# A change to a kernel

A Trainium2 kernel in Tile for eight cores. Each change is traced through the code before it is run; then its result is given, and at the end why.

## The inputs

From the reference program:

~~~python
D_MODEL = 1024
BATCH = 1
SEQ = 256
DEPTH = 1
CHUNK = 64
N_META = 16
EPS = 1e-6
DN_HEADS = 8
DN_HEAD_DIM = 128
DN_QK = DN_HEADS * DN_HEAD_DIM
DN_V = DN_HEADS * DN_HEAD_DIM
CONV_WIDTH = 4
GLA_HEADS = 4
GLA_KEY_DIM = 128
GLA_VAL_DIM = 256
GLA_QK = GLA_HEADS * GLA_KEY_DIM
GLA_V = GLA_HEADS * GLA_VAL_DIM
GLA_RANK = 16
GLA_TAU = 16.0
N_GROUPS = 8
EXPERTS_PER_GROUP = 8
N_EXPERTS = N_GROUPS * EXPERTS_PER_GROUP
TOP_K = 2
D_EXPERT = 512
MOE_BLOCK = 256
IN_SPLITS = (DN_QK, DN_QK, DN_V, DN_V, DN_HEADS, DN_HEADS,
             GLA_QK, GLA_QK, GLA_V, GLA_V, GLA_RANK, D_MODEL, D_MODEL)
D_IN = sum(IN_SPLITS)
kernel_name = 'streaming_hybrid_deltanet_gla_hmoe'
_drawn_inputs = setup_float32
def setup_float32(seed: int = 0) -> dict:
    key = jax.random.key(0)
    ks = jax.random.split(key, 24)
    def nrm(k, shape, scale):
        return jax.random.normal(k, shape, jnp.float32) * scale
    def gain(k, shape):
        return 1.0 + 0.05 * jax.random.normal(k, shape, jnp.float32)
    dt = jnp.exp(jax.random.uniform(ks[5], (DEPTH, DN_HEADS), jnp.float32,
                                    minval=float(np.log(1e-3)), maxval=float(np.log(1e-1))))
    return {
        'x': nrm(ks[0], (BATCH, SEQ, D_MODEL), 1.0),
        'meta_tokens': nrm(ks[1], (N_META, D_MODEL), 1.0),
        'norm_mix': gain(ks[2], (DEPTH, D_MODEL)),
        'w_in': nrm(ks[3], (DEPTH, D_MODEL, D_IN), D_MODEL ** -0.5),
        'conv_dn': nrm(ks[4], (DEPTH, CONV_WIDTH, DN_QK * 2 + DN_V), CONV_WIDTH ** -0.5),
        'a_log': jnp.log(jax.random.uniform(ks[6], (DEPTH, DN_HEADS), jnp.float32, minval=1.0, maxval=16.0)),
        'dt_bias': dt + jnp.log(-jnp.expm1(-dt)),
        'norm_head_dn': gain(ks[7], (DEPTH, DN_HEAD_DIM)),
        'w_proj_dn': nrm(ks[8], (DEPTH, DN_V, D_MODEL), DN_V ** -0.5),
        'w_alpha': nrm(ks[9], (DEPTH, GLA_RANK, GLA_QK), GLA_RANK ** -0.5),
        'b_alpha': nrm(ks[10], (DEPTH, GLA_QK), 0.1),
        'norm_head_gla': gain(ks[11], (DEPTH, GLA_VAL_DIM)),
        'w_proj_gla': nrm(ks[12], (DEPTH, GLA_V, D_MODEL), GLA_V ** -0.5),
        'w_out': nrm(ks[13], (DEPTH, D_MODEL, D_MODEL), D_MODEL ** -0.5),
        'norm_ffn': gain(ks[14], (DEPTH, D_MODEL)),
        'w_group': nrm(ks[15], (DEPTH, D_MODEL, N_GROUPS), D_MODEL ** -0.5),
        'b_group': nrm(ks[16], (DEPTH, N_GROUPS), 0.01),
        'w_router': nrm(ks[17], (DEPTH, D_MODEL, N_EXPERTS), D_MODEL ** -0.5),
        'b_router': nrm(ks[18], (DEPTH, N_EXPERTS), 0.01),
        'w1': nrm(ks[19], (DEPTH, N_EXPERTS, D_MODEL, D_EXPERT), D_MODEL ** -0.5),
        'w3': nrm(ks[20], (DEPTH, N_EXPERTS, D_MODEL, D_EXPERT), D_MODEL ** -0.5),
        'w2': nrm(ks[21], (DEPTH, N_EXPERTS, D_EXPERT, D_MODEL), D_EXPERT ** -0.5),
        'norm_final': gain(ks[22], (D_MODEL,)),
    }
def setup_float32(seed=0):
    import zlib
    import numpy as np
    out = dict(_drawn_inputs(seed))
    spreads = {}
    factors = {'b_group': 5.026, 'b_router': 13.187, 'norm_head_gla': 2.69}
    for name, (base, spread) in spreads.items():
        noise = np.random.default_rng([zlib.crc32(name.encode()), seed]).standard_normal(out[name].shape)
        drawn = base * np.exp(spread * noise) if base else spread * noise
        out[name] = __import__('jax').numpy.asarray(drawn.astype(out[name].dtype))
    for name, factor in factors.items():
        out[name] = (out[name] * factor).astype(out[name].dtype)
    return out
def setup_inputs():
    return {k: jnp.asarray(v).astype(jnp.bfloat16) for k, v in setup_float32(0).items()}
~~~

## The kernel

This version passes the check below. Parts that the changes do not touch are left out, as marked.

~~~python
import numpy as np
from concourse import bass, mybir
F32 = mybir.dt.float32
BF = mybir.dt.bfloat16
HF = mybir.dt.float16
U32 = mybir.dt.uint32
I32 = mybir.dt.int32
AF = mybir.ActivationFunctionType
OP = mybir.AluOpType
AX = mybir.AxisListType
ALLC = ("core_a", "core_b", "hbm")
D = 1024
EPS = 1e-6
CAP = 64
GROUPS = [list(range(8))]
DUMP = None
def input_shard_spec():
    return {
        "a_log": (None, ALLC),
        "dt_bias": (None, ALLC),
        "w_alpha": (None, None, ("core_a", "core_b")),
        "b_alpha": (None, ("core_a", "core_b")),
# ... lines 23 to 33 left out
ARENA_BYTES = 194 * 1024
class Arena:
    def __init__(self, pool, size):
        self.pool, self.holes, self.held = pool, [(0, size)], {}
    def tile(self, shape, dt, name, top=False):
        n = mybir.dt.size(dt)
        for d in shape[1:]:
            n *= d
        n = -(-n // 32) * 32
        holes = list(enumerate(self.holes))
        for i, (o, sz) in holes[::-1] if top else holes:
            if sz >= n:
                if top:
                    self.holes[i:i + 1] = [(o, sz - n)] if sz > n else []
                    o = o + sz - n
                else:
                    self.holes[i:i + 1] = [(o + n, sz - n)] if sz > n else []
                t = self.pool.tile(shape, dt, name=name, offset=o)
                assert name not in self.held, name
                self.held[name] = (o, n)
                return t
        raise ValueError("arena full: %s %d %s" % (name, n, self.holes))
    def free(self, *names):
        for nm in names:
            self.holes.append(self.held.pop(nm))
        self.holes.sort()
        merged = []
        for o, n in self.holes:
            if merged and merged[-1][0] + merged[-1][1] == o:
                merged[-1] = (merged[-1][0], merged[-1][1] + n)
            else:
                merged.append((o, n))
        self.holes = merged
    def room(self, n):
        return any(sz >= n for _, sz in self.holes)
def kernel(tc, ins, outs):
    import contextlib
    nc = tc.nc
    V, S, G, T = nc.vector, nc.scalar, nc.gpsimd, nc.tensor
    out = outs[0]
    sq = nc.sync
    L = 272
    OFF = [0, 16, 144]
    NN = [16, 128, 128]
    es = contextlib.ExitStack()
    with es:
        cp = es.enter_context(tc.tile_pool(name="const", bufs=1))
        mp = Arena(es.enter_context(tc.tile_pool(name="arena", bufs=1)), ARENA_BYTES)
        banks = es.enter_context(contextlib.ExitStack())
        ps = [banks.enter_context(tc.tile_pool(name="ps", bufs=8, space=bass.MemoryType.PSUM))]
        def bank(dt=F32):
            return ps[-1].tile([128, 512 if dt == F32 else 1024], dt, tag="b", name="bk")
        def nosync(inst, *after):
            for a in after:
                tc.add_manual_dep(inst.ins, a.ins.name, mybir.DependencyInfo(mybir.DependencyClass.NoSync, mybir.DependencyReason.DATA), reason="issue order")
            return inst
        S.preload_act_table_set("natural_log_exp_and_others")
        x_t = mp.tile([128, 2, D], BF, name="x_t")
        x_m = mp.tile([16, D], BF, name="x_m")
# ... lines 93 to 95 left out
        S.dma_start(out=x_m[:], in_=ins["meta_tokens"][:, :])
        rwa = cp.tile([8, 128], BF, name="rwa")
        rwc = cp.tile([12, 128], BF, name="rwc")
        S.dma_start(out=rwa[0:8, :], in_=ins["norm_mix"][0, :].rearrange("(k p) -> k p", p=128))
        w_p = mp.tile([128, 8, 256], BF, name="w_p")
        def wproj(q, lo_, nm):
            return q.dma_start(out=w_p[lo_:lo_ + 64], in_=ins[nm][0].rearrange("(h q r) c -> q h (r c)", h=8, r=2))
        wproj(S, 0, "w_proj_dn")
        ci = mp.tile([128, 128], I32, name="ci")
        ri_ = mp.tile([128, 128], I32, name="ri_")
# ... lines 106 to 110 left out
        W = {}
        flight = []
        def paced(dma, nq=2, ahead=4):
            end = flight[-1][1] if flight else 0
            done = [d for d, e_ in flight if e_ <= end - ahead]
            if done:
                tc.add_manual_dep(dma.ins, done[-1].ins.name, mybir.DependencyInfo(mybir.DependencyClass.Sync, mybir.DependencyReason.DATA), reason="pacing")
            flight.append((dma, end + nq))
        def late(inst):
            return tc.keep_in_program_order(inst)
        def wload(name, off, n):
            w = mp.tile([128, 8, n], BF, name="w_" + name)
            paced(sq.dma_start(out=w[:], in_=ins["w_in"][0, :, bass.ds(off, n)].rearrange("(k p) c -> p k c", p=128)))
            W[name] = w
# ... lines 125 to 136 left out
        w_o = mp.tile([128, 8, 128], BF, name="w_o")
        paced(sq.dma_start(out=w_o[:], in_=ins["w_out"][0].rearrange("(p k) c -> p k c", p=128)))
        x_s = mp.tile([128, 2, 128], BF, name="x_s")
        w_ab = mp.tile([128, 8, 2], BF, name="w_ab")
        w_16 = mp.tile([128, 8, 16], BF, name="w_16")
        w_al = cp.tile([16, 128], BF, name="w_al")
        rwb = cp.tile([12, 128], BF, name="rwb")
        row = cp.tile([1, 1042], BF, name="row")
        w_r = cp.tile([128, 72], BF, name="w_r")
        b_r = cp.tile([128, 18], F32, name="b_r")
        g_fin = cp.tile([128, 512], BF, name="g_fin")
        pidc = cp.tile([128, 1], F32, name="pidc")
        ranks = nc.inline_tensor(np.arange(8, dtype=np.float32)[:, None], name="ranks")
        w_lr = mp.tile([128, 8, 16], BF, name="w_lr")
# ... lines 151 to 174 left out
        def stream(limit=96, reserve=0, after=None):
            while todo and limit:
                nm, e, q0 = todo[0]
                if (nm, e) not in we:
                    if not mp.room(8192 + reserve):
                        break
                    we[nm, e] = mp.tile([128, 8, 512] if nm != "w2" else [128, 4, D], BF, name="%s_%d" % (nm, e), top=True)
# ... lines 182 to 196 left out
                if after is not None:
                    tc.add_manual_dep(dma.ins, after.ins.name, mybir.DependencyInfo(mybir.DependencyClass.Sync, mybir.DependencyReason.DATA), reason="behind the exchange")
# ... lines 199 to 202 left out
        ENG = mybir.EngineType
        ms = tc.manual_schedule(engines={ENG.PE, ENG.Activation, ENG.DVE, ENG.Pool})
        ms.__enter__()
        epsc = cp.tile([128, 1], F32, name="epsc")
        V.memset(epsc[:], EPS)
        onesb = cp.tile([128, 128], BF, name="onesb")
        V.memset(onesb[:], 1.0)
        idh = cp.tile([128, 128], HF, name="idh")
        V.tensor_tensor(idh[:], ci[:], ri_[:], OP.is_equal)
        idb = cp.tile([128, 128], BF, name="idb")
        V.tensor_copy(idb[:], idh[:])
        C = {"ui": cp.tile([128, 128], F32, name="f_ui")}
        V.tensor_tensor(C["ui"][:], ci[:], ri_[:], OP.is_ge)
        Cb = {n: cp.tile([128, 128], BF, name="b_" + n) for n in ("ui", "gm")}
# ... lines 217 to 219 left out
        xo = mp.tile([128, 128], I32, name="xo")
        V.tensor_tensor(xo[:], ci[:], ri_[:], OP.bitwise_xor)
        below = mp.tile([128, 128], F32, name="below")
# ... lines 223 to 225 left out
        levT = mp.tile([128, 128], F32, name="levT")
        V.tensor_copy(levT[:], xo[:])
        lm = cp.tile([128, 7, 128], BF, name="lm")
        usb = cp.tile([128, 128], BF, name="usb")
        V.tensor_tensor(usb[:], ci[:], ri_[:], OP.is_gt)
        iof = cp.tile([128, 64], F32, name="iof")
        G.iota(iof[:], [[1, 64]], base=0, channel_multiplier=0, allow_small_or_imprecise_dtypes=True)
        slot = cp.tile([128, 8], F32, name="slot")
        G.iota(slot[0:64, :], [[CAP, 8]], base=0, channel_multiplier=1, allow_small_or_imprecise_dtypes=True)
        G.iota(slot[64:128, :], [[CAP, 8]], base=0, channel_multiplier=1, allow_small_or_imprecise_dtypes=True)
        def exp_(o, i, **kw):
            return S.activation(o, i, AF.Exp, **kw)
        def ln1p_(o, i):
            return S.activation(o, i, AF.Ln, bias=1.0)
        def sigmoid_(o, i):
            exp_(o, i, scale=-1.0)
            ln1p_(o, o)
            exp_(o, o, scale=-1.0)
        def rsqrt_(o, i, scale, n=128):
            S.activation(o, i, AF.Ln, scale=scale, bias=epsc[:n, :])
            return exp_(o, o, scale=-0.5)
        XT = [x_m[:, :], x_t[:, 0, :], x_t[:, 1, :]]
        junk = cp.tile([128, D], BF, name="junk")
        hT = mp.tile([128, 8, L], HF, name="hT")
        xn = mp.tile([128, 3, D], HF, name="xn")
        st = mp.tile([128, 3, 2], F32, name="st")
        jkm = mp.tile([16, D], BF, name="jkm")
        V.scalar_tensor_tensor(jkm[:], XT[0], 1.0, XT[0], OP.mult, OP.mult, accum_out=st[0:16, 0, 0:1])
        for t in (1, 2, 0):
            n = NN[t]
            if t:
                S.activation(junk[:n, :], XT[t], AF.Square, accum_out=st[:n, t, 0:1])
            rsqrt_(st[:n, t, 1:2], st[:n, t, 0:1], 1.0 / D, n)
            V.tensor_scalar(xn[:n, t, :], XT[t], st[:n, t, 1:2], None, OP.mult)
        def warm(n):
            pw0 = bank()
            for _ in range(n):
                T.matmul(pw0[:], onesb[:], onesb[:].unsqueeze(1).to_broadcast([128, 4, 128]), start=True, stop=True)
        warm(10)
        cola = cp.tile([128, 20], F32, name="cola")
# ... lines 266 to 285 left out
        def projT(w, m=128, lo=0):
            p = bank()
            for k in range(8):
                T.matmul(p[0:m, 0:L - lo], w[:, k, 0:m], hT[:, k, lo:L], start=(k == 0), stop=(k == 7))
            return p
        def ft(name, n=L, dt=F32):
            return mp.tile([128, n], dt, name=name)
# ... lines 293 to 300 left out
        CS = {"q": 0, "k": 1, "v": 2}
        def evac0(nm, p):
            S.copy(xc[nm][:, 3:], p[:, 0:L])
        def evac1(nm, p):
            S.activation(y[nm][:], p[:, 0:L], AF.Copy, scale=cwf[:, CS[nm], 3:4])
        def conv(nm):
            for j in range(3):
                V.scalar_tensor_tensor(y[nm][:], xc[nm][:, j:j + L], cwf[:, CS[nm], j:j + 1], y[nm][:], OP.mult, OP.add)
        def sig_steps(o, i):
            return [lambda: exp_(o, i, scale=-1.0), lambda: ln1p_(o, o), lambda: exp_(o, o, scale=-1.0)]
        def ssq(nm):
            p = bank()
            T.matmul(p[:, 0:L], onesb[:], sqq[nm][:], start=True, stop=True)
            return p
        ab = mp.tile([128, 3, 2], F32, name="ab")
        V.memset(ab[:], 0.0)
        gcc = mp.tile([128, 3], F32, name="gcc")
        V.memset(gcc[:], 0.0)
        pz, zst = {}, {}
        szr = mp.tile([128, 2, 2, 128], F32, name="szr")
        zr = mp.tile([128, 2, 256], F32, name="zr")
        def zproj(t):
            pz[t] = bank()
            for j, nm in ((0, "z"), (1, "r")):
                for k in range(8):
                    T.matmul(pz[t][:, j * 128:(j + 1) * 128], hT[:, k, OFF[t + 1]:OFF[t + 1] + 128], W[nm][:, k, :], start=(k == 0), stop=(k == 7))
        def zevac(t):
            S.copy(zr[:, t, :], pz[t][:, 0:256])
            th = ft("thz%d" % t, 256)
            zst[t] = sig_steps(th[:], zr[:, t, :]) + [
                lambda: G.tensor_tensor(szr[:, t].rearrange("p a b -> p (a b)"), th[:], zr[:, t, :], OP.mult)]
# ... lines 332 to 354 left out
        V.tensor_copy(ab[:, 1:3, :], pab[:, 2:6].rearrange("p (t c) -> p t c", t=2))
        S.activation(sqq["k"][:], sil["k"][:], AF.Square)
        evac0("v", pv_)
        evac1("v", pv_)
# ... lines 359 to 361 left out
        xa = mp.tile([128, 3], F32, name="xa")
# ... lines 363 to 370 left out
        onesf = cp.tile([128, 128], F32, name="onesf")
        V.memset(onesf[:], 1.0)
        seg = cp.tile([128, L], F32, name="seg")
# ... lines 374 to 376 left out
        qd2 = mp.tile([128, 2, 2, 128], HF, name="qd2")
        V.memset(qd2[:], 0.0)
        beta = mp.tile([128, 3], F32, name="beta")
        nea = mp.tile([128, 1], F32, name="nea")
        ax_ = mp.tile([128, 3], F32, name="ax_")
        gg = mp.tile([128, 3], F32, name="gg")
# ... lines 383 to 398 left out
        lrT = mp.tile([16, L], HF, name="lrT")
# ... lines 400 to 406 left out
        for t in range(3):
            n = NN[t]
            gb[t] = mp.tile([n, 128], F32, name="gb%d" % t)
            V.tensor_scalar(gb[t][0:n, :], onesf[0:n, :], gg[0:n, t:t + 1], None, OP.mult)
        pgc = bank()
        for t in range(3):
            n = NN[t]
            T.matmul(pgc[0:n, t:t + 1], C["ui"][0:n, 0:n], gg[0:n, t:t + 1], start=True, stop=True)
        pkk = {}
        for t in (1, 2):
            pkk[t] = bank()
            T.matmul(pkk[t][:, 0:128], knT[:, OFF[t]:OFF[t] + 128], knT[:, OFF[t]:OFF[t] + 128], start=True, stop=True)
        pb = bank()
        for t in range(3):
            n = NN[t]
            T.matmul(pb[:, OFF[t]:OFF[t] + n], gb[t][0:n, :], C["ui"][0:n, 0:n], start=True, stop=True)
        V.tensor_tensor(sil["q"][:], y["q"][:], sg["q"][:], OP.mult)
        V.tensor_copy(gcc[0:16, 0:1], pgc[0:16, 0:1])
        V.tensor_copy(gcc[:, 1:3], pgc[:, 1:3])
        ngc = mp.tile([128, 3], F32, name="ngc")
        V.tensor_scalar(ngc[:], gcc[:], -1.0, None, OP.mult)
        S.activation(sqq["q"][:], sil["q"][:], AF.Square)
        gcb = ft("gcb")
        V.tensor_copy(gcb[:], pb[:, 0:L])
        des = {}
        for t in (1, 2, 0):
            n = NN[t]
            de = mp.tile([n, n], F32, name="de%d" % t)
            V.tensor_scalar(de[0:n, 0:n], gcb[0:n, OFF[t]:OFF[t] + n], -1.0, ngc[0:n, t:t + 1], OP.mult, OP.subtract)
            V.tensor_scalar(de[0:n, 0:n], de[0:n, 0:n], 0.0, None, OP.min)
            exp_(de[0:n, 0:n], de[0:n, 0:n])
            des[t] = de
        pss = ssq("q")
        S.activation(ri["q"][:], pss[:, 0:L], AF.Ln, scale=1.0, bias=epsc[:])
        exp_(ri["q"][:], ri["q"][:], scale=-0.5)
        pkk[0] = bank()
        T.matmul(pkk[0][0:16, 0:16], knT[:, 0:16], knT[:, 0:16], start=True, stop=True)
        A = {}
        for t in (1, 2, 0):
            n = NN[t]
            A[t] = mp.tile([n, n], HF, name="A%d" % t)
            V.scalar_tensor_tensor(A[t][0:n, 0:n], pkk[t][0:n, 0:n], beta[0:n, t:t + 1], des[t][0:n, 0:n], OP.mult, OP.mult)
        ams = {}
        def amask(e, t, l0, l1):
            n = NN[t]
            am = mp.tile([n, l1 - l0, n], HF, name="am%d_%d" % (t, l0))
            e.tensor_tensor(am[0:n], A[t][0:n, 0:n].unsqueeze(1).to_broadcast([n, l1 - l0, n]), lm[0:n, l0:l1, 0:n], OP.mult)
            for l in range(l0, l1):
                ams[t, l] = am[0:n, l - l0, :]
        amask(V, 1, 0, 1)
        amask(V, 2, 0, 1)
        amask(V, 0, 0, 4)
        amask(G, 1, 1, 2)
        amask(G, 2, 1, 2)
        for l in range(2, 7):
            amask(G, 1, l, l + 1)
            amask(G, 2, l, l + 1)
        tp = bank(BF)
        T.transpose(tp[:, 0:12], rwb[:], idb[0:12, 0:12])
        colb = cp.tile([128, 12], F32, name="colb")
        V.tensor_copy(colb[:], tp[:, 0:12])
        tp = bank(BF)
        for r in range(2):
            for h in range(2):
                T.transpose(tp[h * 64:(h + 1) * 64, r * 12:(r + 1) * 12], rwb[:, r:128:2], idb[0:12, 0:12])
        colh = cp.tile([128, 2], F32, name="colh")
        for h in range(2):
            V.tensor_copy(colh[h * 64:(h + 1) * 64, :], tp[h * 64:(h + 1) * 64, 0:24].rearrange("p (r c) -> p r c", r=2)[:, :, 8 + h])
        DC = {}
        def level_a(lv):
            st_ = {"lv": lv, "ts": [t for t in (1, 2, 0) if 1 << lv < NN[t]], "nd": {}, "p": {}}
            for t in st_["ts"]:
                n = NN[t]
                st_["nd"][t] = mp.tile([n, 2, n], HF, name="D%d_%d" % (t, lv))
                st_["p"][t] = bank(HF if lv == 0 else F32)
                if lv == 0:
                    T.transpose(st_["p"][t][0:n, 0:n], ams[t, 0], idh[0:n, 0:n])
                else:
                    T.matmul(st_["p"][t][0:n, 0:n], ams[t, lv], DC[t][0:n, 0, :], start=True, stop=True)
            return st_
        def level_b(st_):
            lv = st_["lv"]
            st_["Q"] = {}
            for t in st_["ts"]:
                n = NN[t]
                if lv == 0:
                    V.tensor_tensor(st_["nd"][t][0:n, 1, :], idb[0:n, 0:n], ams[t, 0], OP.subtract)
                else:
                    q = mp.tile([n, n], HF, name="Q%d_%d" % (t, lv))
                    S.copy(q[0:n, 0:n], st_["p"][t][0:n, 0:n])
                    st_["Q"][t] = q
        def level_c(st_):
            lv = st_["lv"]
            for t in st_["ts"]:
                n = NN[t]
                nd = st_["nd"][t]
                if lv == 0:
                    V.tensor_tensor(nd[0:n, 0, :], idb[0:n, 0:n], st_["p"][t][0:n, 0:n], OP.subtract)
                else:
                    dc, q = DC[t], st_["Q"][t]
                    p1 = bank()
                    T.matmul(p1[0:n, 0:n], dc[0:n, 1, :], q[0:n, 0:n], start=True, stop=True)
                    if 2 << lv >= n:
                        V.tensor_tensor(nd[0:n, 0, :], dc[0:n, 0, :], p1[0:n, 0:n], OP.subtract)
                    else:
                        T.matmul(p1[0:n, n:2 * n], q[0:n, 0:n], dc[0:n, 1, :], start=True, stop=True)
                        V.tensor_tensor(nd[0:n], dc[0:n], p1[0:n, 0:2 * n].rearrange("p (a b) -> p a b", a=2), OP.subtract)
            DC.update(st_["nd"])
        class Gather:
            def __init__(self, **dst):
                self.dst = {n: d if type(d) is tuple else (d, n) for n, d in dst.items()}
                own = [n for n, (_, lead) in self.dst.items() if lead == n]
                self.es = contextlib.ExitStack()
                self.cc = self.es.enter_context(tc.collective(replica_groups=GROUPS, shared_outs=[d for d, _ in self.dst.values()], sems=len(own)))
                self.sem = dict(zip(own, self.cc.sems))
            def send(self, *parts):
                total = {}
                for n, src, *how in parts:
                    how = how[0] if how else {"repeat": "R p f -> S p R f"}
                    d, lead = self.dst[n]
                    inc = self.cc.remote_dma_broadcast_einops(d, src, remote_sem=self.sem[lead], **how)
                    got = total.setdefault(lead, [0, []])
                    got[0] += inc
                    got[1].append(d)
                for lead, (inc, ds) in total.items():
                    self.cc.wait_inc(self.sem[lead], inc, acquire=ds)
        DEAL = {"rearrange": "R p S f -> S p R f"}
        lv = level_a(0)
        level_b(lv)
        zproj(0)
        level_c(lv)
        qnT = ft("qnT", L, HF)
        V.scalar_tensor_tensor(qnT[:], sil["q"][:], 128.0 ** -0.5, ri["q"][:], OP.mult, OP.mult)
        conv("v")
        mp.free(*[a + b for a in ("xc", "y", "sg", "sil", "sqq", "ri", "w_") for b in "kq"], "w_v", "x_t", "x_m", "xn", "ci", "ri_", "xo", "below", "levT", "gb0", "gb1", "gb2", "de0", "de1", "de2")
        G1 = mp.tile([128, 8, 512], HF, name="G1")
        G2 = mp.tile([128, 8, 256], HF, name="G2")
        G3 = mp.tile([128, 8, 138], F32, name="G3")
        GE = mp.tile([128, 8, 16], HF, name="GE")
        GY = mp.tile([128, 4, 8, 64], HF, name="GY")
        S4 = mp.tile([128, 4, 8, 4], BF, name="S4")
        OB = mp.tile([128, 2, 2, 8, 64], BF, name="OB")
        pla = bank()
        T.matmul(pla[:, 0:L], w_al[:], lrT[:], start=True, stop=True)
        la, lab, bb = ft("la"), ft("lab"), ft("bb")
        zevac(0)
        zst[0][0]()
        lv = level_a(1)
        S.activation(lab[:], pla[:, 0:L], AF.Abs, bias=colb[:, 10:11])
        level_b(lv)
        V.tensor_scalar(la[:], pla[:, 0:L], colb[:, 10:11], None, OP.add)
        zproj(1)
        exp_(lab[:], lab[:], scale=-1.0)
        level_c(lv)
        ln1p_(lab[:], lab[:])
        a1, a2, a3 = sig_steps(sg["v"][:], y["v"][:])
        zst[0][1]()
        lv = level_a(2)
        level_b(lv)
        zevac(1)
        zst[1][0]()
        a1()
        V.scalar_tensor_tensor(la[:], la[:], 0.0, lab[:], OP.min, OP.subtract)
        pgm = bank()
        for k in range(8):
            T.matmul(pgm[0:16, 0:256], hT[:, k, 0:16], W["gv"][:, k, :], start=(k == 0), stop=(k == 7))
        level_c(lv)
        V.tensor_tensor_scan(bb[:], seg[:], la[:], 0.0, OP.mult, OP.add)
        a2()
        pgv = {}
        lv = level_a(3)
        level_b(lv)
        zst[0][2]()
        zst[0][3]()
        a3()
        b4 = bb[:, 16:L].rearrange("p (c j) -> p c j", j=64)
        dm = mp.tile([128, 4, 64], F32, name="dm")
        G.tensor_tensor(dm[:], b4, b4[:, :, 31:32].to_broadcast([128, 4, 64]), OP.subtract)
        dl = ft("dl")
        V.tensor_scalar(dl[:, 0:16], bb[:, 0:16], bb[:, 15:16], None, OP.subtract)
        V.tensor_tensor(dl[:, 16:L].rearrange("p (c j) -> p c j", j=64), b4, b4[:, :, 63:64].to_broadcast([128, 4, 64]), OP.subtract)
        pgv[0] = bank()
        for k in range(8):
            T.matmul(pgv[0][:, 0:256], hT[:, k, OFF[1]:OFF[1] + 128], W["gv"][:, k, :], start=(k == 0), stop=(k == 7))
        level_c(lv)
        eq, ek, eb, ekd = ft("eq", 256), ft("ek", 256), ft("eb", 256), ft("ekd")
        gvm = mp.tile([16, 256], HF, name="gvm")
        gv = mp.tile([128, 2, 256], HF, name="gv")
        V.tensor_copy(gvm[:], pgm[0:16, 0:256])
        V.tensor_tensor(sil["v"][:], y["v"][:], sg["v"][:], OP.mult)
        vT = sil["v"]
        zst[1][1]()
        lv = level_a(4)
        exp_(ekd[:], dl[:], scale=-1.0 / 16)
        level_b(lv)
        exp_(eb[:], bb[:, 16:L], scale=1.0 / 16)
        pgv[1] = bank()
        for k in range(8):
            T.matmul(pgv[1][:, 0:256], hT[:, k, OFF[2]:OFF[2] + 128], W["gv"][:, k, :], start=(k == 0), stop=(k == 7))
        level_c(lv)
        kdT = ft("kdT", L, HF)
        V.tensor_tensor(kdT[:], pk[:, 0:L], ekd[:], OP.mult)
        S.copy(gv[:, 0, :], pgv[0][:, 0:256])
        dmf = dm[:].rearrange("p c j -> p (c j)")
        sc = 128.0 ** -0.5
        tpn = {}
        for t in range(3):
            n = NN[t]
            tpn[t] = bank(HF)
            T.transpose(tpn[t][0:n, 0:128], knT[:, OFF[t]:OFF[t] + n], idh[:])
            T.transpose(tpn[t][0:n, 128:256], vT[:, OFF[t]:OFF[t] + n], idh[:])
        Eb = ft("Eb")
        egc = mp.tile([128, 3], F32, name="egc")
        bec = mp.tile([128, 3], F32, name="bec")
        eld = mp.tile([128, 3], F32, name="eld")
        exp_(egc[:], gcc[:])
        V.tensor_tensor(bec[:], egc[:], beta[:], OP.mult)
        for t in range(3):
            n = NN[t]
            exp_(eld[0:n, t:t + 1], gcc[0:n, t:t + 1], scale=-1.0, bias=gcb[0:n, OFF[t] + n - 1:OFF[t] + n])
        kb_tok, kd_tok, vb = {}, {}, {}
        for t in range(3):
            for d, nm in ((kb_tok, "kbt"), (kd_tok, "kdt"), (vb, "vb")):
                d[t] = mp.tile([128, 128], HF, name="%s%d" % (nm, t))
        def dn_ops(t, e):
            n = NN[t]
            if e is S:
                S.activation(kb_tok[t][0:n, :], tpn[t][0:n, 0:128], AF.Copy, scale=bec[0:n, t:t + 1])
                S.activation(kd_tok[t][0:n, :], tpn[t][0:n, 0:128], AF.Copy, scale=eld[0:n, t:t + 1])
                S.activation(vb[t][0:n, :], tpn[t][0:n, 128:256], AF.Copy, scale=beta[0:n, t:t + 1])
            else:
                V.tensor_scalar(kb_tok[t][0:n, :], tpn[t][0:n, 0:128], bec[0:n, t:t + 1], None, OP.mult)
                V.tensor_scalar(kd_tok[t][0:n, :], tpn[t][0:n, 0:128], eld[0:n, t:t + 1], None, OP.mult)
                V.tensor_scalar(vb[t][0:n, :], tpn[t][0:n, 128:256], beta[0:n, t:t + 1], None, OP.mult)
        lv = level_a(5)
        level_b(lv)
        dn_ops(0, S)
        dn_ops(1, S)
        zst[1][2]()
        zst[1][3]()
        tp = bank(HF)
        T.transpose(tp[0:16, 0:128], kdT[:, 0:16], idh[:])
        T.transpose(tp[:, 128:256], kdT[:, 16:144], idh[:])
        T.transpose(tp[:, 256:384], kdT[:, 144:272], idh[:])
        level_c(lv)
        kd_m = mp.tile([16, 128], HF, name="kd_m")
        V.tensor_copy(kd_m[:], tp[0:16, 0:128])
        kd = mp.tile([128, 2, 128], HF, name="kd")
        V.tensor_copy(kd[:].rearrange("p t c -> p (t c)"), tp[:, 128:384])
        pqk = {}
        QKT = {}
        dT = {}
        lv = level_a(6)
        level_b(lv)
        exp_(Eb[:], gcb[:])
        S.copy(gv[:, 1, :], pgv[1][:, 0:256])
        for t in (1, 2):
            pqk[t] = bank()
            T.matmul(pqk[t][:, 0:128], knT[:, OFF[t]:OFF[t] + 128], qnT[:, OFF[t]:OFF[t] + 128], start=True, stop=True)
        level_c(lv)
        Dtb = {t: DC[t][0:NN[t], 0, :] for t in range(3)}
        dn_ops(2, V)
        for t in (1, 2):
            dT[t] = ft("dT%d" % t, 128)
            V.tensor_scalar(dT[t][:], gcb[:, OFF[t]:OFF[t] + 128], gcc[:, t:t + 1], 0.0, OP.subtract, OP.min)
            exp_(dT[t][:], dT[t][:])
            G.tensor_tensor(dT[t][:], dT[t][:], Cb["ui"], OP.mult)
        qdT = ft("qdT", L, HF)
        G.tensor_tensor(qdT[:], qnT[:], Eb[:], OP.mult)
        G.memset(OB[:], 0.0)
        ag = Gather(o=G1[:], m=G2[:], h=G3[:], e=GE[:], y0=GY[:, 0], s0=S4[:, 0],
                    y1=GY[:, 1, :, 0:32], y2=GY[:, 2, :, 0:32], y3=GY[:, 3], z1=(GY[:, 1, :, 32:64], "y1"), z2=(GY[:, 2, :, 32:64], "y2"), **{"s%d" % b: (S4[:, b], "y%d" % b) for b in range(1, 4)},
                    **{"f%d%d" % (t, h): OB[:, t, h] for t in range(2) for h in range(2)})
        exp_(eq[:], dmf, scale=1.0 / 16)
        exp_(ek[:], dmf, scale=-1.0 / 16)
        mp.free("la", "lab", "yv", "sgv", "xcv", "dl", "thz0", "thz1", "zr", "w_gv", "w_gq", "w_gk", "w_z", "w_r", "lrT")
        sb, sf = {}, {}
        for c in range(4):
            sf[c], sb[c] = ft("sf%d" % c, 256), ft("sfb%d" % c, 256, BF)
        nwT = {}
        pw = {}
# ... lines 688 to 731 left out
        def headnorm(nm, p, n, dt_):
            s2 = mp.tile([128, 2], F32, name="s2" + nm)
            S.activation(junk[:, 0:n], p[:, 0:n], AF.Square, accum_out=s2[:, 0:1])
            rsqrt_(s2[:, 1:2], s2[:, 0:1], 1.0 / n)
            return s2
# ... lines 737 to 770 left out
        oT = mp.tile([128, 2, 256], HF, name="oT")
# ... lines 772 to 795 left out
        ms.__exit__(None, None, None)
        keep = ("oT", "G1", "G2", "G3", "GE", "GY", "S4", "OB", "siggd", "siggg", "w_p", "w_o", "x_s")
        mp.free(*[n for n in mp.held if n not in keep and n[:3] not in ("w1_", "w2_", "w3_")])
        tp = bank(BF)
        xsT = mp.tile([128, 256], F32, name="xsT")
# ... lines 801 to 803 left out
        gw = cp.tile([128, 72], F32, name="gw")
        V.tensor_scalar(gw[:], w_r[:], colb[:, 11:12], None, OP.mult)
        def keep_warm(n, gate=None):
            pw_ = bank()
            prev = None
            if gate is not None:
                prev = T.matmul(pw_[:, 0:8], onesb[:], gate, start=True, stop=True)
            for _ in range(n):
                m = T.matmul(pw_[:], onesb[:], lm[:, 0:4, :], start=True, stop=True)
                if prev is not None:
                    nosync(m, prev)
                prev = m
        ag.send(("o", oT[:].rearrange("p a b -> p (a b)")))
        stream(7, after=o_last)
        keep_warm(10)
# ... lines 819 to 826 left out
        m1 = mp.tile([128, 256], F32, name="m1")
        V.tensor_tensor(m1[:], pd[:, 0:256], sig["gd"][:], OP.mult)
        m2 = mp.tile([128, 256], F32, name="m2")
        V.tensor_tensor(m2[:], pg[:, 0:256], sig["gg"][:], OP.mult)
        mg = mp.tile([128, 256], HF, name="mg")
        mg_i = V.tensor_tensor(mg[:], m1[:], m2[:], OP.add)
        mp.free("G1", "oT", "siggd", "siggg", "m1", "m2", "w_p")
        ag.send(("m", mg[:], {"repeat": "R (a k) f -> S (R a) k f", "sizes": {"k": 8}}))
        stream(7, after=mg_i)
        pay = mp.tile([128, 138], F32, name="pay")
        payh = pay[:, 0:136].bitcast(HF)
        pe = mp.tile([128, 8, 16], HF, name="pe")
        hsT = mp.tile([128, 256], F32, name="hsT")
# ... lines 840 to 858 left out
        for t in range(2):
            S.activation(junk[:, 0:128], payh[:, t * 128:(t + 1) * 128], AF.Square, accum_out=pay[:, 136 + t:137 + t])
        prt3 = prt[:, 0:144].rearrange("p (t c) -> p t c", t=2)
        pay_i = V.tensor_copy(payh[:, 256:272].rearrange("p (t c) -> p t c", t=2), prt3[:, :, 0:8])
# ... lines 863 to 866 left out
        ps.append(es.enter_context(tc.tile_pool(name="ps2", bufs=6, space=bass.MemoryType.PSUM)))
        psy = es.enter_context(tc.tile_pool(name="psy", bufs=1, space=bass.MemoryType.PSUM))
        keep_warm(6)
        ag.send(("h", pay[:]), ("e", pe[:], DEAL))
        gate = [pay_i]
        stream(reserve=24576, after=gate.pop())
        h2 = G3[:, :, 0:128].bitcast(HF).rearrange("p r (t c) -> p r t c", t=2)
        def st2(name, shape=(), dt=F32):
            return mp.tile([128, 2] + list(shape), dt, name=name)
        def per8(a):
            return a.unsqueeze(2).to_broadcast([128, 2, 8])
        def iof8(n=8):
            return iof[:, 0:n].unsqueeze(1).to_broadcast([128, 2, n])
# ... lines 880 to 916 left out
        cnt = mp.tile([128, 1], F32, name="cnt")
        cnti = mp.tile([128, 1], I32, name="cnti")
        jk8, gsum, gw_ = mp.tile([128, 8], F32, name="jk8"), st2("gsum"), st2("gw_")
# ... lines 920 to 924 left out
        def gates_a():
            for t in range(2):
                V.scalar_tensor_tensor(ei[:, t, :], ple3[:, t, :], rs[:, t:t + 1], b_r[:, 8:16], OP.mult, OP.add)
            for t in range(2):
                V.max(mx2[:, t, :], ei[:, t, :])
            V.tensor_tensor(dv[:], mx2[:, :, 1], mx2[:, :, 0], OP.subtract)
            for t in range(2):
                exp_(jk8[:], lo[:, t, 0:8], bias=nm_[:, t:t + 1], accum_out=gsum[:, t:t + 1])
            rexp.append(exp_(dv[:], dv[:]))
        def gates_b():
# ... lines 935 to 942 left out
            V.tensor_tensor(gt[:], iof8(), per8(ti[:, :, 0]), OP.is_equal)
            V.tensor_tensor(gt2[:], iof8(), per8(ti[:, :, 1]), OP.is_equal)
            V.tensor_tensor(gt[:], gt[:], per8(g12[:, :, 0]), OP.mult)
            V.tensor_tensor(gt2[:], gt2[:], per8(g12[:, :, 1]), OP.mult)
            V.tensor_tensor(gth[:], gt[:], gt2[:], OP.add)
            V.tensor_reduce(cnt[:], p2[:, 0:8], AX.X, OP.max)
            V.tensor_scalar(cnti[:], cnt[:], CAP + 0.5, None, OP.is_gt)
        ob = mp.tile([128, 2, 2, 64], BF, name="ob")
        RES = 9216
        flag = []
        ALL5 = (ENG.PE, ENG.Activation, ENG.DVE, ENG.Pool, ENG.SP)
        def moe(b):
            before = set(mp.held)
            X = "_b%d" % b
            def mt(shape, dt, name):
                return mp.tile(shape, dt, name=name + X)
            if b:
                sb_ = mt([128, 2], F32, "slb")
                V.tensor_scalar(sb_[:], sl[:], -float(b * CAP), None, OP.add)
            else:
                sb_ = sl
            selr = mt([128, 2, CAP], HF, "selr")
            sel = mt([128, 2, CAP], BF, "sel")
            for t in range(2):
                V.tensor_scalar(selr[:, t, :], iof[:], sb_[:, t:t + 1], mr[:, t:t + 1], OP.is_equal, OP.mult)
            for t in range(2):
                G.tensor_scalar(sel[:, t, :], iof[:], sb_[:, t:t + 1], mine[:, t:t + 1], OP.is_equal, OP.mult)
            Y = [psy.tile([128, 512], F32, tag="Y%d" % c, name="Y%d" % c) for c in range(2)]
            xg = mt([128, 8, CAP], HF, "xg")
            px = {}
            for h in range(2):
                px[h] = bank()
                for k in range(4):
                    for t in range(2):
                        T.matmul(px[h][:, k * CAP:(k + 1) * CAP], h2[:, h * 4 + k, t, :], selr[:, t, :], start=(t == 0), stop=(t == 1))
            for t in range(2):
                for c in range(2):
                    for h in range(2):
                        T.matmul(Y[c][h * 64:(h + 1) * 64, 0:256], sel[:, t, :], h2[:, h * 4 + 2 * c:h * 4 + 2 * c + 2, t, :], start=(t == 0), stop=False)
            if b == 0:
                keep_warm(1)
            V.tensor_tensor(xg[:, 0:4, :], px[0][:, 0:256].rearrange("p (k s) -> p k s", k=4),
                            colb[:, 0:4].unsqueeze(2).to_broadcast([128, 4, CAP]), OP.mult)
            for k in range(4, 8):
                S.activation(xg[:, k, :], px[1][:, (k - 4) * CAP:(k - 3) * CAP], AF.Copy, scale=colb[:, k:k + 1])
            if b == 0:
                gates_a()
                gates_b()
            if b == 0:
                stream(reserve=RES, after=gate.pop() if gate else None)
            v1 = mt([128, 2], F32, "v1")
            v2 = mt([128, 2], F32, "v2")
            pos = mt([128, 2], F32, "pos")
            posb = mt([128, 2, 128], HF, "posb")
            pT = mt([128, 256], F32, "pT")
            us = mt([128, 8, 256], BF, "us")
            gsl = mt([64, 8], F32, "gsl")
            late(S.preload_act_table_set("silu_and_others"))
            ph, hid, hT_ = {}, {}, {}
            def load(e):
                if b == 0:
                    return
                for nm in ("w1", "w3", "w2"):
                    w = mp.tile([128, 8, 512] if nm != "w2" else [128, 4, D], BF, name="%s_%d%s" % (nm, e, X), top=True)
                    sq.dma_start(out=w[:], in_=ins[nm][0, e].rearrange("(k p) f -> p k f", p=128))
                    we[nm, e] = w
            def up(e, ks, lo_=0, hi=512):
                for k in ks:
                    for a, nm in ((0, "w1"), (1, "w3")):
                        T.matmul(ph[e][a * 64:(a + 1) * 64, lo_:hi], xg[:, k, :], we[nm, e][:, k, lo_:hi], start=(k == 0), stop=(k == 7))
            def act(e, lo_=0, hi=512):
                n = hi - lo_
                si = mt([64, n], F32, "si%d_%d" % (e, lo_))
                S.activation(si[:], ph[e][0:64, lo_:hi], AF.Silu)
                hid[e, lo_] = mt([64, n], BF, "hid%d_%d" % (e, lo_))
                V.scalar_tensor_tensor(hid[e, lo_][:], si[:], gsl[:, e:e + 1], ph[e][64:128, lo_:hi], OP.mult, OP.mult)
            def turn(e, lo_=0, hi=512):
                n = (hi - lo_) // 128
                pt = bank(BF)
                for f in range(n):
                    T.transpose(pt[:, f * 64:(f + 1) * 64], hid[e, lo_][:, f * 128:(f + 1) * 128], idb[0:64, 0:64])
                h_ = mt([128, n, CAP], BF, "hidT%d_%d" % (e, lo_))
                V.tensor_copy(h_[:].rearrange("p f s -> p (f s)"), pt[:, 0:n * 64])
                for f in range(n):
                    hT_[e, lo_ // 128 + f] = h_[:, f, :]
                mp.free("si%d_%d%s" % (e, lo_, X), "hid%d_%d%s" % (e, lo_, X))
            def down_part(e, f, c):
                for h in range(2):
                    T.matmul(Y[c][h * 64:(h + 1) * 64, 0:256], hT_[e, f], we["w2", e][:, f, h * 512 + c * 256:h * 512 + (c + 1) * 256],
                             start=False, stop=(e == 7 and f == 3))
            def down(e):
                for f in range(4):
                    for c in range(2):
                        down_part(e, f, c)
                sfx = "" if b == 0 else X
                mp.free("w1_%d%s" % (e, sfx), "w3_%d%s" % (e, sfx), "w2_%d%s" % (e, sfx))
                mp.free(*[n for n in mp.held if n.startswith("hidT%d_" % e)])
                if b == 0:
                    stream(reserve=RES, after=gate.pop() if gate else None)
            load(0)
            for e in range(8):
                if b == 0 and e == 3:
                    flag.append(nc.values_load(cnti[0:1, 0:1], min_val=0, max_val=1))
                if b == 0 and e == 6:
                    tc.switch_hint(dict.fromkeys(ALL5, flag[0]), 2, label="more")
                if e < 7:
                    load(e + 1)
                ph[e] = bank()
                up(e, range(0, 6))
                if e:
                    turn(e - 1)
                up(e, range(6, 8))
                if e == 0:
                    pg_ = bank()
                    for t in range(2):
                        T.matmul(pg_[0:64, 0:8], sel[:, t, :], gth[:, t, :], start=(t == 0), stop=(t == 1))
                    V.tensor_copy(gsl[:], pg_[0:64, 0:8])
                act(e)
                if e:
                    down(e - 1)
                else:
                    V.tensor_scalar(v1[:], sb_[:], 0.0, None, OP.is_ge)
                    V.tensor_scalar(v2[:], sb_[:], float(CAP), None, OP.is_lt)
                    V.tensor_tensor(v1[:], v1[:], v2[:], OP.mult)
                    V.scalar_tensor_tensor(pos[:], gi[:], float(CAP), sb_[:], OP.mult, OP.add)
                    V.scalar_tensor_tensor(pos[:], pos[:], 1.0, v1[:], OP.add, OP.mult)
                    V.tensor_scalar(pos[:], pos[:], -1.0, None, OP.add)
                    for t in range(2):
                        V.tensor_scalar(posb[:, t, :], onesf[:], pos[:, t:t + 1], None, OP.mult)
                if e == 1:
                    pp = bank()
                    for t in range(2):
                        T.matmul(pp[:, t * 128:(t + 1) * 128], posb[:, t, :], idh[:], start=True, stop=True)
                    V.tensor_copy(pT[:], pp[:, 0:256])
                if 2 <= e <= 5:
                    for r in (2 * e - 4, 2 * e - 3):
                        V.tensor_scalar(us[:, r, :], pT[:], slot[:, r:r + 1], None, OP.is_equal)
            late(S.preload_act_table_set("natural_log_exp_and_others"))
            turn(7)
            fo = mt([128, 8, 64], HF, "fo")
            sy = mt([128, 2], F32, "sy")
            syh = mt([128, 4], BF, "syh")
            for c in range(2):
                for f in range(4):
                    down_part(7, f, c)
                S.activation(junk[:, 0:256], Y[c][:, 0:256], AF.Square, accum_out=sy[:, c:c + 1])
                G.tensor_copy(syh[:, 2 * c:2 * c + 1], sy[:, c:c + 1])
                G.tensor_tensor(syh[:, 2 * c + 1:2 * c + 2], sy[:, c:c + 1], syh[:, 2 * c:2 * c + 1], OP.subtract)
                V.tensor_tensor(fo[:, 4 * c:4 * c + 4, :].rearrange("p r c -> p (r c)"), Y[c][:, 0:256], g_fin[:, c * 256:(c + 1) * 256], OP.mult)
            sfx = "" if b == 0 else X
            mp.free("w1_7" + sfx, "w3_7" + sfx, "w2_7" + sfx)
            mp.free(*[n for n in mp.held if n.startswith("hidT7_")])
            if b in (1, 2):
                ag.send(("s%d" % b, syh[:]), ("y%d" % b, fo[:, :, 0:32], DEAL), ("z%d" % b, fo[:, :, 32:64], DEAL))
            else:
                ag.send(("s%d" % b, syh[:]), ("y%d" % b, fo[:], DEAL))
            return us
        def finish(b, us, X):
            def mt(shape, dt, name):
                return mp.tile(shape, dt, name=name + X)
            po = {}
            sst = mt([128, 2], F32, "sst")
            rst = mt([128, 2], F32, "rst")
            pr = bank()
            for t in range(2):
                for r in range(8):
                    T.matmul(pr[:, 4 * t:4 * t + 4], us[:, r, t * 128:(t + 1) * 128], S4[:, b, r, :], start=(r == 0), stop=(r == 7))
            V.tensor_reduce(sst[:], pr[:, 0:8].rearrange("p (t c) -> p t c", t=2), AX.X, OP.add)
            rsqrt_(rst[:], sst[:], 1.0 / D)
            for h in range(2):
                po[h] = bank()
            for t in range(2):
                for r in range(8):
                    for h in range(2):
                        T.matmul(po[h][:, t * 64:(t + 1) * 64], us[h * 64:(h + 1) * 64, r, t * 128:(t + 1) * 128], GY[h * 64:(h + 1) * 64, b, r, :],
                                 start=(r == 0), stop=(r == 7))
            for t in range(2):
                for h in range(2):
                    o, p_ = ob[:, t, h, :], po[h][:, t * 64:(t + 1) * 64]
                    if b:
                        V.scalar_tensor_tensor(o, p_, rst[:, t:t + 1], o, OP.mult, OP.add)
                    elif h:
                        S.activation(o, p_, AF.Copy, scale=rst[:, t:t + 1])
                    else:
                        V.tensor_scalar(o, p_, rst[:, t:t + 1], None, OP.mult)
        def collect():
            ag.send(*[("f%d%d" % (t, h), ob[:, t, h, :]) for t in range(2) for h in range(2)])
        def store():
            for t in range(2):
                for h in range(2):
                    sq.dma_start(out=out[0, t * 128:(t + 1) * 128, h * 512:(h + 1) * 512], in_=OB[:, t, h].rearrange("p r c -> p (r c)"))
        def mark():
            return list(mp.holes), dict(mp.held)
        def reset(m):
            mp.holes, mp.held = list(m[0]), dict(m[1])
        us0 = moe(0)
        keep_warm(4)
        ms.__exit__(None, None, None)
        m1 = mark()
        for arm in tc.Switch(dict.fromkeys(ALL5, flag[0]), 2, hint="more"):
            reset(m1)
            G.remote_dma_hostgen_rebase(issue_order_token=ag.cc.token)
            with tc.manual_schedule(engines={ENG.PE, ENG.Activation, ENG.DVE}):
                finish(0, us0, "_f%d" % arm)
                m2 = mark()
                for b in range(1, 4) if arm else ():
                    reset(m2)
                    finish(b, moe(b), "_g%d" % b)
                collect()
        store()
        ag.es.close()
~~~

## The check

Each version is built for the chip and then run in the instruction-level simulator with its race detector on. The run must end, and the outputs must be finite and agree with the reference within bounds. A version can fail by a data race, a semaphore race, a deadlock, NaN or inf, wrong values, a read of memory that it has not written, or a refusal by the build. The simulator fills memory that was never written with NaN and refuses most reads of bytes that still belong to an earlier tile. Tile gives a tile its slot at its first write; tiles of one tag take their slots in the order in which the code first writes them, while other ready work may be reordered; a deadlock over slots is found when the kernel is built. The race detector takes semaphore waits and drains, with what follows from them, as order. Queue order serves between TensorE's matmuls and transposes, except in the row-tile case below; on another engine it does not order a compute instruction's write after an earlier compute instruction's read, whatever the distance. It also counts as data races, when nothing orders them, two engines on one PSUM bank and 32-partition quadrant, reads included; two matmuls from different row tiles of one tiling mode into one bank and quadrant; and two Pool instructions in which different Q7 cores both read or both write the same 16 partitions, the cores being counted from each operand's start partition. A wait on an engine's compute instruction covers its earlier compute instructions. Most reads of SBUF or PSUM bytes last written under another tensor's name are refused, padding included.

## Change 1, to the kernel above

~~~diff
--- before.py
+++ after.py
@@ -544,7 +544,7 @@
         G3 = mp.tile([128, 8, 138], F32, name="G3")
         GE = mp.tile([128, 8, 16], HF, name="GE")
         GY = mp.tile([128, 4, 8, 64], HF, name="GY")
-        S4 = mp.tile([128, 4, 8, 4], BF, name="S4")
+        S4 = mp.tile([128, 4, 8, 4], F32, name="S4")
         OB = mp.tile([128, 2, 2, 8, 64], BF, name="OB")
         pla = bank()
         T.matmul(pla[:, 0:L], w_al[:], lrT[:], start=True, stop=True)
@@ -1080,14 +1080,14 @@
             late(S.preload_act_table_set("natural_log_exp_and_others"))
             turn(7)
             fo = mt([128, 8, 64], HF, "fo")
-            sy = mt([128, 2], F32, "sy")
-            syh = mt([128, 4], BF, "syh")
+            syh = mt([128, 4], F32, "syh")
+            syb = syh[:].bitcast(BF)
+            V.memset(syh[:], 0.0)
             for c in range(2):
                 for f in range(4):
                     down_part(7, f, c)
-                S.activation(junk[:, 0:256], Y[c][:, 0:256], AF.Square, accum_out=sy[:, c:c + 1])
-                G.tensor_copy(syh[:, 2 * c:2 * c + 1], sy[:, c:c + 1])
-                G.tensor_tensor(syh[:, 2 * c + 1:2 * c + 2], sy[:, c:c + 1], syh[:, 2 * c:2 * c + 1], OP.subtract)
+                S.activation(junk[:, 0:256], Y[c][:, 0:256], AF.Square, accum_out=syh[:, 2 * c:2 * c + 1])
+                G.tensor_tensor(syb[:, 4 * c + 3:4 * c + 4], syh[:, 2 * c:2 * c + 1], syb[:, 4 * c + 1:4 * c + 2], OP.subtract)
                 V.tensor_tensor(fo[:, 4 * c:4 * c + 4, :].rearrange("p r c -> p (r c)"), Y[c][:, 0:256], g_fin[:, c * 256:(c + 1) * 256], OP.mult)
             sfx = "" if b == 0 else X
             mp.free("w1_7" + sfx, "w3_7" + sfx, "w2_7" + sfx)
@@ -1106,7 +1106,7 @@
             pr = bank()
             for t in range(2):
                 for r in range(8):
-                    T.matmul(pr[:, 4 * t:4 * t + 4], us[:, r, t * 128:(t + 1) * 128], S4[:, b, r, :], start=(r == 0), stop=(r == 7))
+                    T.matmul(pr[:, 4 * t:4 * t + 4], us[:, r, t * 128:(t + 1) * 128], S4[:, b, r, :].bitcast(BF).rearrange("p (c x) -> p c x", x=2)[:, :, 1], start=(r == 0), stop=(r == 7))
             V.tensor_reduce(sst[:], pr[:, 0:8].rearrange("p (t c) -> p t c", t=2), AX.X, OP.add)
             rsqrt_(rst[:], sst[:], 1.0 / D)
             for h in range(2):
~~~

### Trace

1. The diff, hunk by hunk.
   - Hunk 1: `S4` becomes F32, still `[128, 4, 8, 4]`. It is an arena tile, a shared output of the gather under `s0` to `s3`, and is named in `keep`.
   - Hunk 2, allocation: `sy` goes. `syh` becomes `[128, 4]` F32, `syb` is its bf16 view of 8 columns, and a DVE memset zeroes `syh`.
   - Hunk 2, loop: the ScalarE accumulator output goes to `syh[:, 2c]`. The Pool copy goes, and the Pool subtract writes `syb[:, 4c+3]` from `syh[:, 2c]` and `syb[:, 4c+1]`.
   - Hunk 3: the `pr` matmul's moving operand becomes the odd bf16 columns of `S4[:, b, r, :]`.

2. Space. `S4` was 4·8·4·2 = 256 bytes per partition and is now 512. `syh` was 8 bytes and is now 16, and both round to 32. `sy`, another 32, is gone. The arena thus grows by 256 bytes and loses 32 inside `moe`. The arena total depends on lines left out of `stream` and others, so it cannot be formed. The growth is small, and `stream` asks `mp.room(8192 + reserve)` before it places a weight tile. No finding, with a small remainder of doubt.

3. Which bytes hold what? On little-endian words, fp32 column j covers bf16 columns 2j (low half) and 2j+1 (high half).
   - c = 0: ScalarE writes fp32 column 0, bf16 columns 0 and 1. Column 1 is the sum truncated to bf16. The subtract reads fp32 column 0 and bf16 column 1, and writes bf16 column 3, the high half of fp32 column 1.
   - c = 1: ScalarE writes fp32 column 2, bf16 columns 4 and 5. The subtract reads fp32 column 2 and bf16 column 5, and writes bf16 column 7.
   - Columns 2 and 6 keep the memset's zero.
   All 16 bytes of a partition are therefore written under the name `syh` before the send reads them.

4. Does truncation instead of rounding harm the split? The high part is at most the sum, since the sum is a non-negative sum of squares, and the remainder is below 2^-7 of it. That remainder, rounded to bf16, leaves a relative error around 2^-16. Before, the rounded pair left around 2^-17. Either is far below the bf16 noise of the rest, and `rsqrt_` halves it again. The values hold.

5. Does the accumulator output add to what the memset left? The old code's `sy` was never written before `accum_out=sy[:, c:c + 1]`, so if the old contents were added the unchanged kernel would read unwritten memory. The memset value is zero in any case, so adding would give the same sum. Closed both ways.

6. Order of the writers.
   - The memset is on DVE and the accumulator on ScalarE, with the same bytes. This is a write after a write in one tile, which the scheduler tracks and joins with a wait.
   - The Pool subtract overwrites half of fp32 column 1, which DVE's memset wrote. It also reads column 0, written by ScalarE after its wait on the memset, so the chain memset, accumulate, subtract is ordered even without a separate edge.
   - For c = 1, ScalarE writes bytes 8 to 11 while Pool may be reading bytes 0 to 3 and writing bytes 6 and 7. These are disjoint, so an absent wait would be no race, and a conservative one no cycle, since Pool's c = 0 subtract needs only ScalarE's c = 0 result.
   - Both views are of one tile. The kernel's `payh` view of `pay` is likewise written in part through the bitcast and then sent as F32, so the name stays one.

7. Pool neighbours. The removed `G.tensor_copy` fed the removed form of the subtract, so its wait leaves with it. The two subtracts start at partition 0, and each core keeps its own 16 partitions. Their outputs, columns 3 and 7, are different bytes. The Trainium skill's GPSIMD page warns about one core reading what a different core wrote in the preceding Pool instruction. Here neither subtract reads the other's output. Closed.

8. Operand legality. The subtract takes F32 and bf16 from SBUF and writes bf16 to SBUF, with no PSUM operand; those are the dtypes of the old subtract. The bf16 views start at byte 2 or 6 of an fp32 word, and the Trainium skill's SBUF page allows any start that is a multiple of the element size. The accumulator is F32, so no low-precision sum arises.

9. Does the new memset deadlock DVE, whose order is manual? It sits after `turn(7)`, whose `V.tensor_copy` needs transposes that PE issues before `down_part(7, ...)`. Those transposes need `hid` from `act(7)`, earlier again. If `syh` takes the place of a freed tile such as `si7_0` or `hid7_0`, the readers of that tile are `act(7)` on DVE and the `turn(7)` transposes, all issued earlier.
   In the arm for b = 2, `reset(m2)` may give `syh_b2` the bytes of `syh_b1`, so the memset waits for that send to have read. The send of b = 1 depends on no work of b = 2, and `finish(1, ...)`, whose reads need the gathered data, precedes `finish(2, ...)` but follows `moe(1)`, all before `moe(2)`. No instruction of b = 1 waits on b = 2. No cycle.

10. The transfer. `("s%d" % b, syh[:])` uses `"R p f -> S p R f"`, with source `[128, 4]` F32 and destination `S4[:, b]`, `[128, 8, 4]` F32. The dtypes agree, so there is no cast. The count `inc` comes back from `remote_dma_broadcast_einops` and is passed to `wait_inc`, so no constant becomes stale. For b = 1 to 3, `s` counts on the lead semaphore `y` as before; `s0` has its own. The list for `acquire` still names `S4[:, b]`.

11. The read. `S4[:, b, r, :]` is 4 fp32 columns, 16 contiguous bytes. Its bf16 view has 8, `(c x)` with x = 2 gives c = 4, and x = 1 selects columns 1, 3, 5, 7: high 0, rest 0, high 1, rest 1. For b = 0, r = 0 the bytes start at 2 with a step of 4 bytes; for b = 1, r = 3 at (32 + 12)·4 + 2 = 178; for b = 3, r = 7 at (96 + 28)·4 + 2 = 498, the last read ending at 498 + 12 + 2 = 512, the row's end. The output `pr[:, 4t:4t + 4]` still has 4 columns, and `V.tensor_reduce` adds the same four terms. Both operands are bf16. The strided SBUF operand only costs speed. Slicing and then `.bitcast` followed by `.rearrange` is the form of `h2` on `G3`. The low halves, arbitrary mantissa bits that could be a NaN pattern as bf16, are skipped by x = 1, so none enters the product.

12. Weighing. No fault has been followed to a failure. The riskiest new access is the strided bf16 read of gathered fp32 words, closed by `[:, :, 1]` together with the write to `syb[:, 4 * c + 3:4 * c + 4]`. After it comes the mixed three-engine writing of `syh`, closed by the chain memset, accumulate, subtract within one tile. The unseen arena margin is a residual risk. The forecast is a pass.

Verdict before the run: it passes the check (chance of passing: 85 in 100).

### Result

The version passed the check.

## Why change 1 passed

A near version read memory that it had not written, or went out of bounds:

~~~text
concourse.bass_interp.WorkerFailure: Worker process crashed during simulation: 1 (exit code 1), 2 (exit code 1), 3 (exit code 1), 4 (exit code 1), 5 (exit code 1), 6 (exit code 1), 7 (exit code 1), 8 (exit code 1)
Worker 1 raised RuntimeError: Attempt to read data for sbuf tensor syh_b0_1799 (id: 317) accessed memory that's potentially conflicting with
- G2_613 (line 51, id: 130)
(The other workers' errors are in this exception's `raised`, and on stderr.)
~~~

From that version to this one (the hunks that bear on the fault; 2 others are left out):

~~~diff
--- before.py
+++ after.py
@@ -1081,11 +1081,12 @@
             turn(7)
             fo = mt([128, 8, 64], HF, "fo")
-            syh = mt([128, 2, 4], BF, "syh")
-            sy = syh[:].rearrange("p c x -> p (c x)").bitcast(F32).rearrange("p (c x) -> p c x", c=2)[:, :, 0]
+            syh = mt([128, 4], F32, "syh")
+            syb = syh[:].bitcast(BF)
+            V.memset(syh[:], 0.0)
             for c in range(2):
                 for f in range(4):
                     down_part(7, f, c)
-                S.activation(junk[:, 0:256], Y[c][:, 0:256], AF.Square, accum_out=sy[:, c:c + 1])
-                G.tensor_tensor(syh[:, c, 2:3], sy[:, c:c + 1], syh[:, c, 1:2], OP.subtract)
+                S.activation(junk[:, 0:256], Y[c][:, 0:256], AF.Square, accum_out=syh[:, 2 * c:2 * c + 1])
+                G.tensor_tensor(syb[:, 4 * c + 3:4 * c + 4], syh[:, 2 * c:2 * c + 1], syb[:, 4 * c + 1:4 * c + 2], OP.subtract)
                 V.tensor_tensor(fo[:, 4 * c:4 * c + 4, :].rearrange("p r c -> p (r c)"), Y[c][:, 0:256], g_fin[:, c * 256:(c + 1) * 256], OP.mult)
             sfx = "" if b == 0 else X
@@ -1093,7 +1094,7 @@
             mp.free(*[n for n in mp.held if n.startswith("hidT7_")])
             if b in (1, 2):
-                ag.send(("s%d" % b, syh[:].rearrange("p c x -> p (c x)")), ("y%d" % b, fo[:, :, 0:32], DEAL), ("z%d" % b, fo[:, :, 32:64], DEAL))
+                ag.send(("s%d" % b, syh[:]), ("y%d" % b, fo[:, :, 0:32], DEAL), ("z%d" % b, fo[:, :, 32:64], DEAL))
             else:
-                ag.send(("s%d" % b, syh[:].rearrange("p c x -> p (c x)")), ("y%d" % b, fo[:], DEAL))
+                ag.send(("s%d" % b, syh[:]), ("y%d" % b, fo[:], DEAL))
             return us
         def finish(b, us, X):
~~~

The riskiest place is the payload. `ag.send(("s%d" % b, syh[:]), ...)` reads all 16 bytes of each partition, while the accumulators and subtracts write only 12: bytes 0 to 3 and 8 to 11 from `accum_out=syh[:, 2 * c:2 * c + 1]`, and bytes 6 to 7 and 14 to 15 through `syb[:, 4 * c + 3:4 * c + 4]`. Bytes 4 to 5 and 12 to 13, bf16 columns 2 and 6, are only written by `V.memset(syh[:], 0.0)`.

The near version had no memset. Its `syh` of `[128, 2, 4]` got bf16 columns 0 and 1 from ScalarE and column 2 from the subtract. Column 3 of each c had no writer, yet the send took the whole row. The message names `syh_b0_1799` as conflicting with `G2_613`: those bytes still belonged to `G2`. It does not name the reading instruction. Of the two printed readers of `syh` it must be the send, since the subtract reads only written columns.

The deciding rule is the check's own: most reads of SBUF or PSUM bytes last written under another tensor's name are refused, padding included. Whether a later reader uses column 3 makes no difference to that rule. The new matmul skips the low halves with `[:, :, 1]`, but the memset is what makes the send legal.

On a chip. No chip run of this version is shown, and a pass in the simulator leaves that open.

The trace in hindsight. The forecast was right. Step 3 decided it: it lists every byte and notes that "Columns 2 and 6 keep the memset's zero", so the send finds all 16 bytes written under `syh`.

Step 8 is false in "start at byte 2 or 6 of an fp32 word". A word has bytes 0 to 3; columns 1, 3, 5 and 7 start at tile bytes 2, 6, 10 and 14, each byte 2 of its word. They are 2-byte aligned, so its conclusion holds.

Step 12 ranks the strided matmul read first, while the near run shows the padding read by the send to be the sharper risk.

Step 2 rested on left-out lines; the pass settles that the arena has room. It also settles for the checker the mixed-engine order of step 6, and the cycle question of step 9 as far as the build and the arm that ran go; which arm ran is not shown.

To carry over. When a payload is repacked with gaps that its consumer skips, check that each byte the whole-tile send reads was written under that tile's own name; here a memset had to cover the padding.
